# A change to a kernel

A Trainium2 kernel in Tile. Each change is traced through the code before it is run; then its result is given, and at the end why.

## The inputs

From the reference program:

~~~python
D_MODEL = 1024
BATCH = 1
SEQ = 1024
DEPTH = 2
DEC_BATCH = 8
DEC_SEQ = 1
PAST_LEN = 8192
PAGE_SIZE = 128
N_MIXERS = 2
N_CONV_LAYERS = (DEPTH + 1) // 2
N_RWKV_LAYERS = DEPTH // 2
N_META = 16
CONV_WIDTH = 31
CONV_BUF = CONV_WIDTH - 1
HEAD_SIZE = 64
N_HEADS = D_MODEL // HEAD_SIZE
D_FF = 4 * D_MODEL
DECAY_LORA = 64
AAA_LORA = 64
GATE_LORA = 128
RMS_EPS = 1e-6
LN_EPS = 1e-5
GN_EPS = 64e-5
L2_EPS = 1e-12
kernel_name = "hybrid_conformer_conv_rwkv7_step"
_drawn_inputs = setup_inputs
def setup_inputs(seed: int = 0) -> dict:
    key = jax.random.key(seed)
    ks = iter(jax.random.split(key, 64))
    D = D_MODEL
    NC = N_CONV_LAYERS
    NR = N_RWKV_LAYERS
    def nrm(shape, scale):
        return jax.random.normal(next(ks), shape, jnp.float32) * scale
    def uni(shape, lo, hi):
        return jax.random.uniform(next(ks), shape, jnp.float32, lo, hi)
    return {
        "x_prompt": nrm((BATCH, SEQ, D), 1.0),
        "x_sample": nrm((DEC_BATCH, DEC_SEQ, D), 1.0),
        "state_conv": nrm((NC, DEC_BATCH, CONV_BUF, D), 0.5),
        "state_shift": nrm((NR, DEC_BATCH, D), 1.0),
        "state_wkv": nrm((NR, DEC_BATCH, N_HEADS, HEAD_SIZE, HEAD_SIZE), 0.3),
        "meta_tokens": nrm((N_META, D), 1.0),
        "norm_mix": 1.0 + nrm((DEPTH, D), 0.05),
        "norm_mlp": 1.0 + nrm((DEPTH, D), 0.05),
        "norm_final": 1.0 + nrm((D,), 0.05),
        "conv_w_pw1": nrm((NC, D, 2 * D), D ** -0.5),
        "conv_b_pw1": nrm((NC, 2 * D), 0.02),
        "conv_w_dw": nrm((NC, CONV_WIDTH, D), CONV_WIDTH ** -0.5),
        "conv_b_dw": nrm((NC, D), 0.02),
        "conv_ln_g": 1.0 + nrm((NC, D), 0.05),
        "conv_ln_b": nrm((NC, D), 0.02),
        "conv_w_pw2": nrm((NC, D, D), D ** -0.5),
        "conv_b_pw2": nrm((NC, D), 0.02),
        "rwkv_x_mix": uni((NR, 6, D), 0.0, 1.0),
        "rwkv_w_r": nrm((NR, D, D), D ** -0.5),
        "rwkv_w_k": nrm((NR, D, D), D ** -0.5),
        "rwkv_w_v": nrm((NR, D, D), D ** -0.5),
        "rwkv_w_o": nrm((NR, D, D), D ** -0.5),
        "rwkv_w0": uni((NR, D), -3.0, 1.0),
        "rwkv_w1": nrm((NR, D, DECAY_LORA), 0.5 * D ** -0.5),
        "rwkv_w2": nrm((NR, DECAY_LORA, D), 0.5 * DECAY_LORA ** -0.5),
        "rwkv_a0": nrm((NR, D), 0.1),
        "rwkv_a1": nrm((NR, D, AAA_LORA), 0.5 * D ** -0.5),
        "rwkv_a2": nrm((NR, AAA_LORA, D), 0.5 * AAA_LORA ** -0.5),
        "rwkv_g1": nrm((NR, D, GATE_LORA), D ** -0.5),
        "rwkv_g2": nrm((NR, GATE_LORA, D), GATE_LORA ** -0.5),
        "rwkv_k_k": 0.85 + nrm((NR, D), 0.05),
        "rwkv_k_a": 1.0 + nrm((NR, D), 0.05),
        "rwkv_r_k": nrm((NR, N_HEADS, HEAD_SIZE), 0.1),
        "rwkv_gn_g": 1.0 + nrm((NR, D), 0.05),
        "rwkv_gn_b": nrm((NR, D), 0.02),
        "w_mlp_in": nrm((DEPTH, D, D_FF), D ** -0.5),
        "w_mlp_out": nrm((DEPTH, D_FF, D), D_FF ** -0.5),
    }
def setup_inputs(seed=0):
    import zlib
    import numpy as np
    out = dict(_drawn_inputs(seed))
    spreads = {}
    factors = {'conv_b_pw1': 2.681, 'conv_ln_b': 3.063, 'rwkv_gn_g': 3.55, 'rwkv_gn_b': 8.0}
    for name, (base, spread) in spreads.items():
        noise = np.random.default_rng([zlib.crc32(name.encode()), seed]).standard_normal(out[name].shape)
        drawn = base * np.exp(spread * noise) if base else spread * noise
        out[name] = __import__('jax').numpy.asarray(drawn.astype(out[name].dtype))
    for name, factor in factors.items():
        out[name] = (out[name] * factor).astype(out[name].dtype)
    return out
~~~

## The kernel

This version passes the check below. Parts that the changes do not touch are left out, as marked.

~~~python
from contextlib import ExitStack
from itertools import chain
import concourse.bass as bass
import concourse.tile as tile
from concourse import mybir
from concourse.masks import make_identity
F32 = mybir.dt.float32
F32R = mybir.dt.float32r
BF16 = mybir.dt.bfloat16
AF = mybir.ActivationFunctionType
ALU = mybir.AluOpType
AX = mybir.AxisListType
PSUM = bass.MemoryType.PSUM
P = 128
D = 1024
KT = D // P
DFF = 4096
META = 16
SEQ = 1024
DEC = 8
NP_TOK = META + SEQ
T = NP_TOK + DEC
CW = 31
CB = CW - 1
HS = 64
NCH = 1 + SEQ // HS
# ... lines 27 to 30 left out
CHUNKS = [(1, 4), (5, 4), (9, 4), (13, 4)]
N2 = 352
G2 = [(16, 328), (344, 352), (696, 352)]
GN = [(lo + i, min(128, n - i)) for lo, n in G2 for i in range(0, n, 128)]
GN_OF = [[i for i, (lo, n) in enumerate(GN) if a <= lo < a + w] for a, w in G2]
# ... lines 36 to 41 left out
def hybrid_step(tc, x_prompt, x_sample, state_conv, state_shift, state_wkv, meta_tokens,
# ... lines 43 to 52 left out
    with ctx:
        def pool(stack, name, bufs, **kw):
            return stack.enter_context(tc.tile_pool(name=name, bufs=bufs, reuse_waits="tile", **kw))
        consts = pool(ctx, "consts", 1)
        ident = consts.tile([P, P], F32, name="ident")
# ... lines 58 to 60 left out
        eps_t = consts.tile([P, 4], F32, name="eps_t")
# ... lines 62 to 72 left out
        d_y = dram.tile([T, D], F32, name="d_y")
        d_z = dram.tile([P, KT, T], F32, name="d_z")
# ... lines 75 to 77 left out
        d_lr = dram.tile([2, P, KT, 2, P], F32, name="d_lr")
# ... lines 79 to 108 left out
        cur = {}
        def open_tmp(stack, nmax, tag, bufs=3, **kw):
# ... lines 111 to 113 left out
        def stat(name, tag, bufs, w=None):
            return cur["stat"].tile([P, w or cur["n"]], F32, name=name, tag=tag, bufs=bufs)
        def open_weights(stack, raw_bufs, bufs, tag):
            if raw_bufs:
                cur["raw"] = pool(stack, f"wraw{tag}", raw_bufs)
            cur["wsp"] = pool(stack, f"wsp{tag}", 1)
            cur["bufs"] = bufs
        def split(hi, lo, src, eng_lo):
            nc.scalar.copy(hi, src)
            eng_lo.tensor_sub(lo, src, hi.bitcast(F32))
        def load_raw(src, shape, name):
            a, b = shape
            raw = cur["raw"].tile([P, 8 * P], F32, name=f"{name}_raw", tag="raw")
            nc.sync.dma_start(raw[:, :a * b].rearrange("p (a b) -> p a b", a=a), src)
            return raw
        def load_w(src, shape, name, eng_lo, tag="w", raw=None):
            a, b = shape
            if raw is None:
                raw = load_raw(src, shape, name)
            nb = cur["bufs"][tag]
            hi = cur["wsp"].tile([P, 8 * P], F32R, name=f"{name}_hi", tag=tag + "h", bufs=nb)
            lo = cur["wsp"].tile([P, 8 * P], F32R, name=f"{name}_lo", tag=tag + "l", bufs=nb)
# ... lines 136 to 146 left out
        def blocks_of(raw):
            return raw.rearrange("p (a b) -> p a b", a=KT)
        def col_stream(cols, ahead):
            raws = {}
            for i in range(len(cols)):
# ... lines 152 to 154 left out
                yield blocks_of(raws.pop(i))
        def mm3(ps, w, act, first, last):
            nc.tensor.matmul(ps, w[0], act[0], start=first, stop=False)
            nc.tensor.matmul(ps, w[1], act[0], start=False, stop=False)
            nc.tensor.matmul(ps, w[0], act[1], start=False, stop=last)
        def bank(name, tag="mm"):
            return cur[tag].tile([P, 512], F32, name=name, tag=tag)
# ... lines 162 to 171 stand in the diff
        def tt(name, tag):
            return cur["tmp"].tile([P, cur["n"]], F32, name=name, tag=tag)
        def mean_parts(src, n, name, square, tag="acc"):
            accs = []
# ... lines 176 to 189 left out
        def mean_bcast(accs, n, name):
            ps = bank(f"st_{name}", "x")
            for i, acc in enumerate(accs):
                nc.tensor.matmul(ps[:, :n], ones_d, acc[:, :n], start=i == 0, stop=i == len(accs) - 1)
            return ps
        def square_sums(n, name, place, engs, own=False):
            out, first = [], []
            def add(k, src):
                sq = place(k)
                nc.scalar.activation(sq, src, AF.Square)
                i = k % len(engs)
                if k >= KT - 2:
                    out.append(sq)
                elif k < len(engs):
                    (out if own else first).append(sq)
                else:
                    a = b = out[i][:, :n] if i < len(out) else None
                    if a is None:
                        out.append(stat(f"acc_{name}{i}", f"acc{i}", 1))
                        a, b = out[i][:, :n], first[i]
                    engs[i].tensor_add(a, b, sq)
            return add, out
        def rstd_of(ps, n, eps_i, name, tag="rs", bufs=2):
            sd = stat(f"sd_{name}", "sd", 1)
            nc.scalar.activation(sd[:, :n], ps[:, :n], AF.Sqrt, bias=eps_t[:, eps_i:eps_i + 1])
            rs = stat(f"rs_{name}", tag, bufs)
# ... lines 216 to 227 stand in the diff
            it = iter(gen)
            while True:
                with tc.high_priority(offset=offset):
                    try:
                        wait = next(it)
                    except StopIteration:
                        return
                yield wait
        def filler(points, *streams):
            its = [(chain.from_iterable(gens), n) for gens, n in streams]
# ... lines 238 to 250 left out
        def mlp(layer, groups, lag, eng_w, eng_h, fill=None, done=None):
# ... lines 252 to 254 left out
            def load_in(j):
                return load_col(w_in, j, f"wi{layer}_{groups[0][0]}_{j}", eng_w)
            def load_out(b):
                for i in range(2):
                    src = w_out[2 * b * P:(2 * b + 2) * P, i * 4 * P:(i + 1) * 4 * P].rearrange("(j p) c -> p j c", p=P)
                    yield load_w(src, (2, 4 * P), f"wo{layer}_{groups[0][0]}_{b}_{i}", eng_w)
            def inp(j, w, group):
                gn, hv, n, ah, al, rs, hid_pool = group
                if j % 2 == 0:
                    hid[gn, j // 2] = [hid_pool.tile([P, 2, cur["wide"]], F32R, name=f"h{q}{layer}{gn}_{j}", tag=f"h{q}") for q in "hl"]
                hh, hl = hid[gn, j // 2]
# ... lines 266 to 272 stand in the diff
            def out(b, i, w, group):
                gn, hv, n, ah, al, rs, hid_pool = group
                hh, hl = hid[gn, b]
                for m in range(4):
                    ps = bank(f"out{layer}_{b}_{gn}_{4 * i + m}")
                    for j in range(2):
                        mm3(ps[:, :n], [part[:, j, m * P:(m + 1) * P] for part in w], (hh[:, j, :n], hl[:, j, :n]), j == 0, j == 1)
                    with tc.high_priority(offset=HA):
                        nc.vector.tensor_add(hv[:, 4 * i + m, :], hv[:, 4 * i + m, :], ps[:, :n])
# ... lines 282 to 287 left out
            last = nj - 1
# ... lines 289 to 306 left out
        with ExitStack() as l0:
# ... lines 308 to 311 left out
            actp = [pool(l0, f"actp0{i}", 1) for i in range(2)]
# ... lines 313 to 324 left out
            def segments(g):
                c0, n = G0[g]
                out = []
                for c in range(0, n, P):
# ... lines 329 to 333 left out
                    lo, hi = max(a, META), min(b, NP_TOK)
# ... lines 335 to 353 left out
            def load_vecs(tiles):
                for i in tiles:
                    st = cur["raw"].tile([P, D], F32, name=f"stg{i}", tag="raw")[:, :P]
# ... lines 357 to 364 left out
                wst = cur["raw"].tile([P, D], F32, name="wst", tag="raw")[:CW, :]
# ... lines 366 to 435 left out
                sd = [decp.tile([P, D], F32, name=f"sdec{i}", tag="st", bufs=2)[:4 * CB, :] for i in range(2)]
# ... lines 437 to 522 left out
            def post(g):
# ... lines 524 to 529 left out
                hv = h[g][:, :, :n]
                ah, al, rs = mlp_in(actp[1], hv, n, 0, f"m0{g}", sums)
# ... lines 532 to 598 left out
        lm = ctx.enter_context(ExitStack())
        masks = pool(lm, "masks", 1)
# ... lines 601 to 606 left out
        def block_ind(w, name, view):
# ... lines 608 to 613 left out
            q = masks.tile([P, v.shape[1]], F32, name=name + "q")
            nc.vector.tensor_reduce(q, v, axis=AX.X, op=ALU.add)
            return q
        par32 = block_ind(32, "par32", lambda t: t.rearrange("p (b q) -> p q b", q=2))
        nmask = masks.tile([P, 32], F32, name="nmask")
        nc.vector.tensor_scalar(nmask, m_ar[:, :32], par32[:, 0:1], None, op0=ALU.mult)
        nc.vector.scalar_tensor_tensor(nmask, m_ar[:, 32:HS], par32[:, 1:2], nmask, op0=ALU.mult, op1=ALU.add)
        hsum = masks.tile([P, P], F32, name="hsum")
# ... lines 622 to 627 stand in the diff
        lw = ctx.enter_context(ExitStack())
        wk = pool(lw, "wk", 1, side="right")
        ld = ctx.enter_context(ExitStack())
        open_tmp(ld, N1, "1", 3, side="right")
        PB = [2 * p for p in range(KT)]
        hsel = masks.tile([P, PB[-1] + P], F32, name="hsel")
# ... lines 634 to 642 left out
        half = masks.tile([P, 2 * KT], F32, name="half")
        for i, b in enumerate(("w0", "a0")):
            nc.vector.tensor_scalar(half[:, i * KT:(i + 1) * KT], pvec[:, col[b]:col[b] + KT], 0.5, None, op0=ALU.mult)
        hvec = lambda b, p: half[:, (b == "a0") * KT + p:(b == "a0") * KT + p + 1]
        wc = masks.tile([P, KT, NCH], F32, name="wc")
        ddec = masks.tile([P, KT, 6, DEC], F32, name="ddec")
        negs = masks.tile([P, 2 * KT], F32, name="negs")
        for i, b in enumerate(("k_k", "k_a")):
            nc.vector.tensor_scalar(negs[:, i * KT:(i + 1) * KT], pvec[:, col[b]:col[b] + KT], -1.0, None, op0=ALU.mult)
        nvec = lambda b, p: negs[:, (b == "k_a") * KT + p:(b == "k_a") * KT + p + 1]
# ... lines 653 to 667 stand in the diff
        def second(parts, name):
            raw = lorap.tile([P, D], F32, name=name)
            for rows, src in parts:
                nc.sync.dma_start(raw[rows], src)
            return blocks_of(raw)
# ... lines 673 to 678 stand in the diff
            nm = lambda s, *a: f"{s}{g}" + "".join(f"_{x}" for x in a)
            hx = hnp.tile([P, KT, 1 + N1], F32, name=nm("hx"), tag="hx")
            if g == 0:
                nc.gpsimd.memset(hx[:, :, 0:1], 0.0)
                nc.sync.dma_start(hx[:, :, 1:1 + n], d_hn[:, :, :n])
            else:
                nc.sync.dma_start(hx[:, :, :1 + n], d_hn[:, :, c0 - 1:c0 + n])
            yield
            xx = hnp.tile([P, KT, N1], F32, name=nm("xx"), tag="xx")
            for k in range(KT):
# ... lines 689 to 716 stand in the diff
            for g in range(4):
                for p in range(KT):
                    yield "r", g, p
                    yield "v", g, p
# ... lines 721 to 734 left out
        def keys(g, fill):
            c0, n = G1[g]
            nm = lambda s, *a: f"{s}{g}" + "".join(f"_{x}" for x in a)
            mix = prep[g][0]
            act = [mix(2, k) for k in range(KT)]
            pn = bank(nm("pn"), "x")
            add_pn = lambda: None
            def to_pn(p, sq):
                return lambda: nc.tensor.matmul(pn[:, :n], head_sel(p), sq[:, :n], start=p == 0, stop=p == KT - 1)
            for p in range(KT):
                yield
                ps = proj(next(wrkv), act, n, nm("k", p), fill)
                k_ = pr.tile([P, N1], F32, name=nm("st", p), tag="st", bufs=2)
                nc.scalar.copy(k_[:, :n], ps[:, :n])
                nc.sync.dma_start(d_k[:, p, c0:c0 + n], k_[:, :n])
                sq = pr.tile([P, N1], F32, name=nm("sq", p), tag="rk", bufs=2)
                nc.scalar.activation(sq[:, :n], ps[:, :n], AF.Square, scale=vec("k_k", p))
                add_pn()
                add_pn = to_pn(p, sq)
            r16 = lorap.tile([P, N1], F32, name=nm("r16"), tag="lf")
            r16p = norm[g] = [lorap.tile([P, N1], F32R, name=nm("r16" + q), tag="r16" + q, bufs=2)[:, :n] for q in "hl"]
            add_pn()
            nc.vector.tensor_scalar(r16[:, :n], pn[:, :n], L2_EPS * L2_EPS, None, op0=ALU.max)
            nc.scalar.activation(r16[:, :n], r16[:, :n], AF.Sqrt)
            nc.vector.reciprocal(r16[:, :n], r16[:, :n])
            split(*r16p, r16[:, :n], nc.vector)
        carry = {"tail": lambda: None}
        def mixer_in(g, tick):
            c0, n = G1[g]
            npr = min(c0 + n, NP_TOK) - c0
            a0 = META if g == 0 else 0
            ch0, ncg = CHUNKS[g]
            nm = lambda s, *a: f"{s}{g}" + "".join(f"_{x}" for x in a)
            smask = hnp.tile([P, N1], F32, name=nm("smask"), tag="smask")
            nc.gpsimd.memset(smask, 1.0)
            nc.gpsimd.memset(smask[:, 0:1], 0.0)
# ... lines 771 to 777 stand in the diff
                    cur_, nxt = nxt, load(p + 1) if p + 1 < KT else None
                    yield p, cur_
            def mixed(i):
                return [mix(i, k) for k in range(KT)]
# ... lines 782 to 796 stand in the diff
                        nc.tensor.matmul(ps[:, npr:], w[:, j + 1, :], sps[:, k], start=False, stop=k == KT - 1)
                return ps
            lg = lorap.tile([P, N1], F32, name=nm("lg"), tag="lg")
            def decay_rate(ws):
                ps = narrow(ws, "wa")
                nc.scalar.activation(lwa[0][HALF[0], :n], ps[HALF[0]], AF.Tanh)
                nc.scalar.copy(lwa[1][HALF[1], :n], ps[HALF[1]])
            def gate(ws):
                ps = narrow(ws, "g")
                nc.scalar.activation(lg[:, :n], ps, AF.Tanh, scale=0.5)
# ... lines 807 to 828 left out
            def finish(p, rk, ab, vv):
                def trace():
# ... lines 831 to 874 left out
                    bv = t_("bv", p, "bv", 2)
# ... lines 876 to 882 left out
            late, later = (lambda: lambda: None), lambda: None
            for p, rk2 in ahead_of(fetch):
# ... lines 885 to 890 left out
                gt = t_("gt", p, "gt", 2)
# ... lines 892 to 895 left out
                for i, (t, b, nb, sign) in enumerate(((cum, "w", "w0", 0.5), (nav, "a", "a0", -0.5))):
                    pl = lora2(wa2, p, lwa[i], f"{b}{p}")
# ... lines 898 to 927 left out
                ab = pr.tile([P, 5, 4, HS], F32, name=nm("ab", p), tag="ab", bufs=2)
                for s in segs:
# ... lines 930 to 933 left out
                    nc.vector.tensor_mul(out(0), two(rk2[:, 0:3:2, :]), e)
                    nc.vector.tensor_mul(out(2), two(wa[:, :2, :]), cols(em, s).unsqueeze(2).broadcast_to([P, s[2], 2, s[3]]))
                if npr < n:
                    for i, src in enumerate((ex[:, 4, 1:1 + DEC], km[:, npr:n], nkk[:, npr:n], bb[:, npr:n])):
# ... lines 938 to 943 stand in the diff
                            pass
                        ks = keys(g + 1, both)
                        next(ks)
                    for _ in keys_of(p):
                        next(ks, None)
# ... lines 949 to 957 stand in the diff
            nc.gpsimd.memset(st["sv"][HALF[q], :, q, :], 0.0)
        xas = [wk.tile([P, KT, 2, P], F32, name=f"xa{i}") for i in range(2)]
        for t in xas:
            for q in range(2):
                nc.gpsimd.memset(t[HALF[1 - q], :, q, HS:], 0.0)
        def inverses(c, n):
            B = n * 32
            blocks = lambda d: d[c:c + n].rearrange("c k (e s) t -> (c k e) s t", s=32)
            ni = wk.tile([P, 32, 32], F32, name=f"ni{c}", tag="ni")[:B]
            nc.sync.dma_start(ni, blocks(d_n))
            yield 5
            for j in range(30, 0, -1):
                wd = 31 - j
                o = wk.tile([P, 256], F32, name=f"tt{c}_{j}", tag="tt")[:B, :j * wd].rearrange("p (s t) -> p s t", t=wd)
                nc.vector.tensor_mul(o, ni[:, :j, j:j + 1].broadcast_to([B, j, wd]), ni[:, j:j + 1, j + 1:].broadcast_to([B, j, wd]))
                nc.vector.tensor_add(ni[:, :j, j + 1:], ni[:, :j, j + 1:], o)
                if j % 4 == 0:
                    yield 1.5
# ... lines 976 to 981 stand in the diff
        flat = lambda t: t.rearrange("p k t -> p (k t)")
# ... lines 983 to 992 stand in the diff
                nc.sync.dma_start(xa[HALF[q], :, q, :], d_ab[c, HALF[q], :, 0, :])
            bk = w_([P, KT, P], "bk", c)
            nc.sync.dma_start(bk[HALF[0]], d_ab[c, HALF[0], :, 1, :])
            for i in range(2):
                nc.sync.dma_start(bk[HALF[1], :, i * HS:(i + 1) * HS], d_ab[c, HALF[1], :, 1, (1 - i) * HS:(2 - i) * HS])
            nr, no = w_([P, KT, 2, HS], "nr", c, bufs=2), w_([P, KT, 32], "no", c)
            p32 = w_([P, KT, 32], "p32", c, bufs=2)
# ... lines 1000 to 1005 left out
            for j in range(0, KT, 2):
# ... lines 1007 to 1010 left out
                pv = ps.rearrange("p (i q x) -> p i q x", i=2, q=2)
                for q in range(2):
                    r_k = HALF[1 - q]
                    nc.scalar.copy(no[Q[2 * q], j:j + 2, :], pv[Q[2 * q], :, q, 32:64])
                    nc.vector.tensor_mul(xa[r_k, j:j + 2, q, :HS], pv[r_k, :, q, :HS], mk[r_k, :, :HS])
                nc.vector.tensor_mul(nr[:, j:j + 2].rearrange("p i q x -> p (i q) x"),
                                     ps.rearrange("p (i x) -> p i x", x=P)[:, :, HS:],
                                     m_ar[:, HS:].unsqueeze(1).broadcast_to([P, 4, HS]))
                if j == 2:
                    yield RW[1]
            x32 = w_([P, KT, 32], "x32", c)
            nc.vector.transpose(flat(x32), flat(p32))
# ... lines 1023 to 1035 stand in the diff
            sv, uv = st["sv"], st["uv"]
            def quads(name, pairs, lhs, rhs):
                ps = bank(f"{name}{c}", "w")
                for p in range(KT):
# ... lines 1040 to 1072 left out
            _, pv = quads("po", up, lambda i, p: gg[Q[i], p, :], lambda i, p: p32[Q[i], p, :])
# ... lines 1074 to 1121 left out
            st["done"] = c
            yield RW[8]
        CHUNK_WAIT = sum(RW)
        def recurrence():
            for c in range(NCH):
                yield from chunk(c)
        RC = 0
        RE = 0
        NG = 0
# ... lines 1131 to 1136 stand in the diff
                w = next(rec)
                if w is None:
                    break
                st["credit"] -= w
            st["credit"] = min(st["credit"], 0)
        def decode_step():
            with ExitStack() as s:
                dk = pool(s, "dk", 1)
                for q in range(4):
                    pt = bank(f"pdd{q}", "x")
                    for i in range(2):
                        nc.tensor.transpose(pt[:6 * DEC, i * P:(i + 1) * P],
                                            ddec[:, 2 * q + i].rearrange("p i b -> p (i b)"), ident)
                    dst = tt(f"dst{q}", "t2")[:6 * DEC, :256]
                    nc.scalar.copy(dst, pt[:6 * DEC, :256])
                    nc.scalar.dma_start(d_dec.rearrange("i b d -> (i b) d")[:, q * 256:(q + 1) * 256], dst)
                    yield 3
                dq = dk.tile([P, 6, HS], F32, name="dq")
                nc.scalar.dma_start(dq, d_dec.rearrange("i b (h c) -> (b h) i c", c=HS))
                yield 6
                sa = dk.tile([P, HS], F32, name="sa")
                yd = dk.tile([P, HS], F32, name="yd")
# ... lines 1159 to 1169 stand in the diff
                    nc.vector.tensor_mul(t4, S, overv(2))
                    nc.vector.tensor_reduce(sa[:, vs], t4, axis=AX.X, op=ALU.add)
                    nc.vector.tensor_mul(S, S, overv(0))
                    nc.vector.tensor_mul(t4, overk(sa[:, vs]), overv(3))
                    nc.vector.tensor_add(S, S, t4)
                    nc.vector.tensor_mul(t4, overk(dq[:, 5, vs]), overv(1))
                    nc.vector.tensor_add(S, S, t4)
                    nc.vector.tensor_mul(t4, S, overv(4))
                    nc.vector.tensor_reduce(yd[:, vs], t4, axis=AX.X, op=ALU.add)
# ... lines 1179 to 1207 stand in the diff
                z = cur["eq"].tile([P, KH * P], F32, name=f"ez{i}_{hf}", tag="eq")
                for k in range(KH):
                    p = hf * KH + k
                    nc.scalar.activation(z[:, k * n:(k + 1) * n], pt[:, k * n:(k + 1) * n], AF.Identity, scale=vec("gn_g", p), bias=vec("gn_b", p))
# ... lines 1212 to 1262 stand in the diff
                    add(m, h1[:, m, :n])
                    fill()
            def final(g):
                lo, n = G2[g]
                hv = hl[g][:, :, :n]
                accs = mean_parts(hv, n, f"f{g}", True, "facc")
                yield 3
                for k in range(KT):
                    if k % 2:
                        nc.scalar.activation(hv[:, k, :], hv[:, k, :], AF.Copy, scale=vec("norm_final", k))
# ... lines 1273 to 1289 left out
                for j, i in enumerate(starts):
# ... lines 1291 to 1293 left out
                    ot = (outp if g < 2 else cur["raw"]).tile([P, D], F32, name=f"ot{g}_{i}", tag="raw")
                    for hf in range(2):
# ... lines 1296 to 1301 left out
                        else:
                            nc.vector.tensor_scalar(ot[:w, cs], pt[:w, :], ss[:w, j:j + 1], None, op0=ALU.mult)
# ... lines 1304 to 1308 left out
            def until(last):
                while st["done"] < last:
                    with tc.high_priority(offset=RE):
                        wait = next(rec)
# ... lines 1313 to 1319 stand in the diff
                hv = hl[g][:, :, :n]
                return (g, hv, n, *mlp_in(actp, hv, n, 1, f"m1{g}", sums), hidp)
# ... lines 1322 to 1330 stand in the diff
                    pass
            lw.close()
            outp = pool(l1, "outp", 1)
            cur["wide"] = max(n for lo, n in G2[1:])
            right = dict(side="right")
            residp2, actp2, hidp2 = pool(l1, "resid2", 2, **right), pool(l1, "actp2", 1, **right), pool(l1, "hidp2", 2, **right)
            fill, rest = filler(2 * KT, ([ng2], NGB))
            add, sums = sums_of(1)
            mixer_out(1, residp2, actp, fill, add)
# ... lines 1340 to 1345 left out
            add, sums = sums_of(2)
            mixer_out(2, residp2, actp2, fill, add)
            end = []
            def done(g):
# ... lines 1350 to 1365 left out
def kernel(**inputs):
# ... lines 1367 to 1371 left out
    for name in _INS:
        a = _np.ascontiguousarray(inputs[name])
        arrays[f"in_{name}_dram"] = a
        args.append(nc.dram_tensor(f"in_{name}_dram", a.shape, mybir.dt.from_np(a.dtype), kind="ExternalInput").ap())
    for i, (shape, dtype) in enumerate(_OUTS):
        dt = mybir.dt.from_np(_np.dtype(dtype))
        args.append(nc.dram_tensor(f"out_{i}_dram", shape, dt, kind="ExternalOutput").ap())
# ... lines 1379 to 1382 left out
~~~

## The check

Each version is built for the chip and then run in the instruction-level simulator with its race detector on. The run must end, and the outputs must be finite and agree with the reference within bounds. A version can fail by a data race, a semaphore race, a deadlock, NaN or inf, wrong values, a read of memory that it has not written, or a refusal by the build. The simulator fills memory that was never written with NaN and refuses most reads of bytes that still belong to an earlier tile. Tile gives a tile its slot at its first write; tiles of one tag take their slots in the order in which the code first writes them, while other ready work may be reordered; a deadlock over slots is found when the kernel is built. The race detector takes semaphore waits and drains, with what follows from them, as order. Queue order serves between TensorE's matmuls and transposes, except in the row-tile case below; on another engine it does not order a compute instruction's write after an earlier compute instruction's read, whatever the distance. It also counts as data races, when nothing orders them, two engines on one PSUM bank and 32-partition quadrant, reads included; two matmuls from different row tiles of one tiling mode into one bank and quadrant; and two Pool instructions in which different Q7 cores both read or both write the same 16 partitions, the cores being counted from each operand's start partition. A wait on an engine's compute instruction covers its earlier compute instructions. Most reads of SBUF or PSUM bytes last written under another tensor's name are refused, padding included.

## Change 1, to the kernel above

~~~diff
--- before.py
+++ after.py
@@ -162,10 +162,14 @@
         def dense(w, act, n, name, fill=None):
             ps = bank(f"ps_{name}")
             for k in range(KT):
-                mm3(ps[:, :n], (w[0][:, k, :], w[1][:, k, :]), (act[0][:, k, :n], act[1][:, k, :n]), k == 0, k == KT - 1)
+                mm3(ps[:, :n], (w[0][:, k, :], w[1][:, k, :]), [tile_of(part, k)[:, :n] for part in act], k == 0, k == KT - 1)
                 if fill and k == KT // 2 - 1:
                     fill()
             return ps
+        def tile_of(act, k):
+            return act[k] if isinstance(act, list) else act[:, k]
+        def new_acts(pl, name, nmax):
+            return [[pl.tile([P, nmax], F32R, name=f"{name}_{q}{k}", tag=f"act{q}{k}") for k in range(KT)] for q in "hl"]
         def new_act(pl, name, nmax, tag="act"):
             return (pl.tile([P, KT, nmax], F32R, name=f"{name}_h", tag=f"{tag}h"),
                     pl.tile([P, KT, nmax], F32R, name=f"{name}_l", tag=f"{tag}l"))
@@ -216,12 +220,19 @@
             nc.vector.reciprocal(rs[:, :n], sd[:, :n])
             return rs
         def mlp_in(pl, hv, n, layer, name, sums):
-            rs = rstd_of(mean_bcast(sums, n, name), n, 0, name, "rsm", 2)
-            ah, al = new_act(pl, name, cur["wide"])
+            late = []
+            def rs():
+                if not late:
+                    late.append(rstd_of(mean_bcast(sums, n, name), n, 0, name, "rsm", 2))
+                return late[0]
+            ah, al = (new_acts if layer else new_act)(pl, name, cur["wide"])
+            if not layer:
+                rs()
             for k in range(KT):
                 g = vec("norm_mlp", layer * KT + k)
-                nc.scalar.activation(ah[:, k, :n], hv[:, k, :], AF.Copy, scale=g)
-                nc.vector.scalar_tensor_tensor(al[:, k, :n], hv[:, k, :], g, ah[:, k, :n].bitcast(F32),
+                hi, lo = tile_of(ah, k), tile_of(al, k)
+                nc.scalar.activation(hi[:, :n], hv[:, k, :], AF.Copy, scale=g)
+                nc.vector.scalar_tensor_tensor(lo[:, :n], hv[:, k, :], g, hi[:, :n].bitcast(F32),
                                                op0=ALU.mult, op1=ALU.subtract)
             return ah, al, rs
         def ranked(offset, gen):
@@ -266,7 +277,7 @@
                 ps = dense(w, (ah, al), n, f"in{layer}_{j}_{gn}", fill)
                 with tc.high_priority(offset=HR):
                     r = tt(f"r{layer}_{j}_{gn}", "t1")
-                    nc.vector.scalar_tensor_tensor(r[:, :n], ps[:, :n], 0.0, rs[:, :n], op0=ALU.max, op1=ALU.mult)
+                    nc.vector.scalar_tensor_tensor(r[:, :n], ps[:, :n], 0.0, rs()[:, :n], op0=ALU.max, op1=ALU.mult)
                     s = tt(f"s{layer}_{j}_{gn}", "t2")
                     nc.scalar.activation(s[:, :n], r[:, :n], AF.Square)
                     split(hh[:, j % 2, :n], hl[:, j % 2, :n], s[:, :n], eng_h)
@@ -622,6 +633,7 @@
         nc.vector.memset(hsum, 0.0)
         for sl in HALF:
             nc.vector.memset(hsum[sl, sl], 1.0)
+        cur["raw"] = pool(lm, "wrawd", 5)
         cur["mm"] = pool(lm, "psum1", 4, space=PSUM)
         cur["x"] = pool(lm, "psx1", 1, space=PSUM)
         cur["w"] = pool(lm, "psw", 3, space=PSUM)
@@ -653,15 +665,14 @@
         omka = masks.tile([P, KT], F32, name="omka")
         nc.vector.tensor_scalar(omka, pvec[:, col["k_a"]:col["k_a"] + KT], -1.0, 1.0, op0=ALU.mult, op1=ALU.add)
         hnp = pool(ld, "hnp", 1)
-        cur["raw"] = pool(ld, "wrawd", 5)
-        wide = pool(ld, "wided", 2)
-        mixp = pool(ld, "mixp", 25)
+        wide = pool(ld, "wided", 4)
+        mixp = pool(ld, "mixp", 24)
         lorap = pool(ld, "lorap", 1)
         pr = pool(ld, "pr", 1)
-        def open_ep(stack, bufs, tag):
+        def open_ep(stack, tag, **bufs):
             for name in ("ey", "ebv", "egt", "eq"):
-                cur[name] = pool(stack, name + tag, bufs if name == "ey" else 1)
-        open_ep(ld, 1, "d")
+                cur[name] = pool(stack, name + tag, bufs.get(name, 1))
+        open_ep(ld, "d", ey=2)
         lwa = [lorap.tile([P, N1], F32, name=f"l{b}") for b in "wa"]
         for i, t in enumerate(lwa):
             nc.scalar.copy(t[HALF[1 - i]], hsel[HALF[1 - i], 0:1].broadcast_to([HS, N1]))
@@ -673,6 +684,23 @@
         wg2 = second([(slice(0, P), rwkv_g2[0])], "wg2")
         wa2 = second([(HALF[0], rwkv_w2[0]), (HALF[1], rwkv_a2[0])], "wa2")
         prep, norm = {}, {}
+        sst = cur["raw"].tile([P, D], F32, name="sst", tag="raw")
+        nc.scalar.dma_start(sst[:DEC, :], state_shift[0])
+        sps = masks.tile([P, KT, DEC], F32, name="sps")
+        def shift_in():
+            pv = bank("pss", "x")
+            for k in range(KT):
+                nc.tensor.transpose(pv[:, k * DEC:(k + 1) * DEC], sst[:DEC, k * P:(k + 1) * P], ident[:DEC, :DEC])
+            nc.scalar.copy(sps.rearrange("p k b -> p (k b)"), pv[:, :KT * DEC])
+        def shift_out(hx, npr):
+            so = cur["raw"].tile([P, D], F32, name="so", tag="raw")
+            for half in range(2):
+                pv = bank(f"pso{half}")
+                for q in range(4):
+                    nc.tensor.transpose(pv[:DEC + 1, q * P:(q + 1) * P], hx[:, half * 4 + q, npr:npr + DEC + 1], ident)
+                nc.scalar.copy(so[:DEC + 1, half * 512:(half + 1) * 512], pv[:DEC + 1, :])
+            nc.scalar.dma_start(o_shift_prompt[0], so[0:1, :])
+            nc.scalar.dma_start(o_shift_sample[0], so[1:DEC + 1, :])
         def prepare(g):
             c0, n = G1[g]
             npr = min(c0 + n, NP_TOK) - c0
@@ -689,28 +717,13 @@
                 (nc.gpsimd if k % 3 == 2 else nc.vector).tensor_sub(xx[:, k, :npr], hx[:, k, 0:npr], hx[:, k, 1:1 + npr])
                 yield
             if npr < n:
-                sst = cur["raw"].tile([P, D], F32, name="sst", tag="raw")
-                nc.scalar.dma_start(sst[:DEC, :], state_shift[0])
-                pv = bank("pv", "x")
-                for k in range(KT):
-                    nc.tensor.transpose(pv[:, k * DEC:(k + 1) * DEC], sst[:DEC, k * P:(k + 1) * P], ident[:DEC, :DEC])
-                sps = hnp.tile([P, KT, DEC], F32, name=nm("sps"), tag="sps")
-                nc.scalar.copy(sps.rearrange("p k b -> p (k b)"), pv[:, :KT * DEC])
                 nc.vector.tensor_sub(xx[:, :, npr:n], sps, hx[:, :, 1 + npr:1 + n])
-                so = cur["raw"].tile([P, D], F32, name="so", tag="raw")
-                for half in range(2):
-                    pv = bank(f"pso{half}", "x")
-                    for q in range(4):
-                        nc.tensor.transpose(pv[:DEC + 1, q * P:(q + 1) * P], hx[:, half * 4 + q, npr:npr + DEC + 1], ident)
-                    nc.scalar.copy(so[:DEC + 1, half * 512:(half + 1) * 512], pv[:DEC + 1, :])
-                nc.scalar.dma_start(o_shift_prompt[0], so[0:1, :])
-                nc.scalar.dma_start(o_shift_sample[0], so[1:DEC + 1, :])
             def mix(i, k):
                 t = mixp.tile([P, N1], F32, name=nm("mx", i, k), tag="mx")
                 nc.vector.scalar_tensor_tensor(t[:, :n], xx[:, k, :n], vec("x_mix", i * KT + k), hx[:, k, 1:1 + n],
                                                op0=ALU.mult, op1=ALU.add)
                 return t[:, :n]
-            prep[g] = mix, hx, sps if npr < n else None
+            prep[g] = mix, hx
         def blocks_used():
             for p in range(KT):
                 yield "k", 0, p
@@ -771,7 +784,7 @@
             nc.gpsimd.memset(smask[:, a0:a0 + ncg * HS].rearrange("p (c t) -> p c t", t=HS)[:, :, 0:1], 0.0)
             if npr < n:
                 nc.gpsimd.memset(smask[:, npr:n], 0.0)
-            mix, hx, sps = prep.pop(g)
+            mix, hx = prep.pop(g)
             def ahead_of(load):
                 nxt = load(0)
                 for p in range(KT):
@@ -782,15 +795,16 @@
             HK = KT // 2
             def narrow_w(i, name):
                 out = []
-                for hf in range(2):
-                    raw = wide.tile([P, D], F32, name=nm(name, hf) + "_raw", tag="wide")
-                    nc.sync.dma_start(blocks_of(raw), d_lr[i, :, hf * HK:(hf + 1) * HK].rearrange("p k s c -> p (k s) c"))
-                    out.append(blocks_of(raw))
+                for q in range(HK):
+                    raw = wide.tile([P, 4 * P], F32, name=nm(name, q) + "_raw", tag="wide")
+                    v = raw.rearrange("p (a b) -> p a b", a=4)
+                    nc.sync.dma_start(v, d_lr[i, :, 2 * q:2 * q + 2].rearrange("p k s c -> p (k s) c"))
+                    out.append(v)
                 return out
             def narrow(ws, name):
                 ps = bank(nm("p", name))[:, :n]
                 for k in range(KT):
-                    w, j = ws[k // HK], k % HK * 2
+                    w, j = ws[k // 2], k % 2 * 2
                     nc.tensor.matmul(ps, w[:, j, :], hx[:, k, 1:1 + n], start=k == 0, stop=False)
                     nc.tensor.matmul(ps[:, :npr], w[:, j + 1, :], hx[:, k, :npr], start=False, stop=k == KT - 1 and npr == n)
                     if npr < n:
@@ -938,6 +952,8 @@
                         dd(p, i, src)
                     dd(p, 5, vv[:, npr:n])
                 late = finish(p, rk, ab, vv)
+                if g == 3 and p == 2:
+                    shift_out(hx, npr)
                 if g < 3:
                     if p == 0:
                         for _ in ranked(PP, prepare(g + 1)):
@@ -949,9 +965,10 @@
             def tail():
                 later()
                 late()()
-                st["ready"] = CHUNKS[g][0] + 3
+                for c, k in ([(0, 1)] if g == 0 else []) + [(ch0, ncg)]:
+                    invs.append(inverses(c, k))
             carry["tail"] = tail
-        st = {"done": -1, "ready": -1, "credit": 0.0}
+        st = {"done": -1, "inv": -1, "credit": 0.0}
         for name, shape in (("sv", [P, KT, 2, HS]), ("uv", [P, KT, 2, HS])):
             st[name] = wk.tile(shape, F32, name=name)
         for q in range(2):
@@ -976,6 +993,7 @@
             nc.gpsimd.memset(ni.rearrange("p s t -> p (s t)")[:, 0:1024:33], 1.0)
             nc.sync.dma_start(blocks(d_p), ni)
             yield 1
+            st["inv"] = c + n - 1
         RW = [4.0, 2.4, 3.12, 5.0, 5.0, 1.28, 3.12, 0.8, 3.0]
         w_ = lambda shape, name, c, tag=None, bufs=1: wk.tile(shape, F32, name=f"{name}{c}", tag=tag or name, bufs=bufs)
         kv = lambda t: t.rearrange("p (k v) -> p k v", k=KT)
@@ -983,10 +1001,6 @@
         Q = [slice(32 * i, 32 * i + 32) for i in range(4)]
         chunks = {}
         def front(c):
-            if c == 0:
-                yield from inverses(0, 1)
-            if c % 4 == 1:
-                yield from inverses(c, 4)
             xa = xas[c % 2]
             for q in range(2):
                 nc.gpsimd.memset(xa[HALF[1 - q], :, q, :HS], 0.0)
@@ -1023,13 +1037,13 @@
             chunks[c] = xa, bk, nr, no, p32, x32, vt
             yield RW[2]
         def step(c):
-            if c < NCH and c <= st["ready"]:
+            if c < NCH and c <= st["inv"]:
                 if c not in fronts:
                     fronts[c] = front(c)
                 next(fronts[c], None)
         fronts = {}
         def chunk(c):
-            while c > st["ready"]:
+            while c > st["inv"]:
                 yield None
             yield from fronts.setdefault(c, front(c))
             xa, bk, nr, no, p32, x32, vt = chunks.pop(c)
@@ -1131,6 +1145,13 @@
         FN = 0
         PP = 0
         rec = ranked(RC, recurrence())
+        invs = []
+        def invert():
+            while invs:
+                wait = next(invs[0], None)
+                if wait is not None:
+                    return wait
+                invs.pop(0)
         def advance(wait, last):
             st["credit"] += wait
             while st["credit"] > 0 and st["done"] < last:
@@ -1159,11 +1180,11 @@
                 HV = HS // 16
                 s_in = state_wkv[0].rearrange("b h v k -> (b h) v k")
                 s_out = o_wkv_sample[0].rearrange("b h v k -> (b h) v k")
-                rows = lambda t: t[:, :HV * HS].rearrange("p (v k) -> p v k", k=HS)
+                rows = lambda t: t.rearrange("p (v k) -> p v k", k=HS)
                 for hv in range(HS // HV):
                     vs = slice(hv * HV, (hv + 1) * HV)
-                    S = rows(cur["ey"].tile([P, 4 * P], F32, name=f"Sdec{hv}", tag="ey"))
-                    t4 = rows(cur["eq"].tile([P, 4 * P], F32, name=f"t4{hv}", tag="eq"))
+                    S = rows(dk.tile([P, HV * HS], F32, name=f"Sdec{hv}", tag="S", bufs=2))
+                    t4 = rows(dk.tile([P, HV * HS], F32, name=f"t4{hv}", tag="t4"))
                     nc.sync.dma_start(S, s_in[:, vs, :])
                     overv = lambda i: dq[:, i:i + 1, :].broadcast_to([P, HV, HS])
                     overk = lambda t: t.unsqueeze(2).broadcast_to([P, HV, HS])
@@ -1179,29 +1200,19 @@
                     nc.sync.dma_start(s_out[:, vs, :], S)
                     yield 4
                 nc.scalar.dma_start(d_y[NP_TOK:].rearrange("b (h c) -> (b h) c", c=HS), yd)
-        def norm_gate(i):
-            lo, n = GN[i]
+        def norm_gate(units):
             KH, NH = KT // 2, KT
-            for hf in range(2):
-                ps_ = slice(hf * KH, (hf + 1) * KH)
-                y, bv, gt, sq = (cur[tag].tile([P, KH * P], F32, name=f"{tag}{i}_{hf}", tag=tag) for tag in ("ey", "ebv", "egt", "eq"))
-                nc.sync.dma_start(y[:n], d_y[lo:lo + n, hf * KH * P:(hf + 1) * KH * P])
-                yield 3
-                heads = lambda t: t[:n].rearrange("t (h v) -> t h v", v=HS)
-                ms = cur["eq"].tile([P, 2, NH], F32, name=f"ems{i}_{hf}", tag="ems")
-                over = lambda j: ms[:n, j].unsqueeze(2).broadcast_to([n, NH, HS])
-                nc.vector.tensor_reduce(ms[:n, 0], heads(y), axis=AX.X, op=ALU.add)
-                nc.vector.scalar_tensor_tensor(heads(y), over(0), -1.0 / HS, heads(y), op0=ALU.mult, op1=ALU.add)
-                nc.scalar.activation(sq[:n], y[:n], AF.Square)
-                yield 2
-                fm = lambda t: t[:, :KH * n].rearrange("p (k t) -> p k t", k=KH)
+            heads = lambda t, n: t[:n].rearrange("t (h v) -> t h v", v=HS)
+            fm = lambda t, n: t[:, :KH * n].rearrange("p (k t) -> p k t", k=KH)
+            behind = None
+            def load_rest(i, hf, y):
+                lo, n = GN[i]
+                bv, gt = (cur[tag].tile([P, KH * P], F32, name=f"{tag}{i}_{hf}", tag=tag) for tag in ("ebv", "egt"))
                 for t, src in ((bv, d_bv), (gt, d_g)):
-                    nc.sync.dma_start(fm(t), src[:, ps_, lo:lo + n])
-                nc.vector.tensor_reduce(ms[:n, 1], heads(sq), axis=AX.X, op=ALU.add)
-                nc.scalar.activation(ms[:n, 1], ms[:n, 1], AF.Sqrt, scale=1.0 / HS, bias=eps_t[:n, 2:3])
-                nc.vector.reciprocal(ms[:n, 1], ms[:n, 1])
-                nc.vector.tensor_mul(heads(y), heads(y), over(1))
-                yield 2.5
+                    nc.sync.dma_start(fm(t, n), src[:, hf * KH:(hf + 1) * KH, lo:lo + n])
+                return i, hf, y, bv, gt
+            def second_half(i, hf, y, bv, gt):
+                lo, n = GN[i]
                 pt = bank(f"yn{i}_{hf}", "w")
                 for k in range(KH):
                     nc.tensor.transpose(pt[:, k * n:(k + 1) * n], y[:n, k * P:(k + 1) * P], ident[:n, :n])
@@ -1212,51 +1223,79 @@
                 w = KH * n
                 nc.vector.tensor_add(z[:, :w], z[:, :w], bv[:, :w])
                 nc.vector.tensor_mul(z[:, :w], z[:, :w], gt[:, :w])
-                nc.sync.dma_start(d_z[:, ps_, lo:lo + n], fm(z))
-                yield 2.5
+                nc.sync.dma_start(d_z[:, hf * KH:(hf + 1) * KH, lo:lo + n], fm(z, n))
+            for i, hf in ((i, hf) for i in units for hf in range(2)):
+                while st["done"] < NEED[i]:
+                    yield 1
+                lo, n = GN[i]
+                y = cur["ey"].tile([P, KH * P], F32, name=f"ey{i}_{hf}", tag="ey")
+                nc.sync.dma_start(y[:n], d_y[lo:lo + n, hf * KH * P:(hf + 1) * KH * P])
+                if behind:
+                    behind = load_rest(*behind)
+                yield 3
+                ms = cur["eq"].tile([P, 2, NH], F32, name=f"ems{i}_{hf}", tag="ems")
+                sq = cur["eq"].tile([P, KH * P], F32, name=f"eq{i}_{hf}", tag="eq")
+                over = lambda j: ms[:n, j].unsqueeze(2).broadcast_to([n, NH, HS])
+                nc.vector.tensor_reduce(ms[:n, 0], heads(y, n), axis=AX.X, op=ALU.add)
+                nc.vector.scalar_tensor_tensor(heads(y, n), over(0), -1.0 / HS, heads(y, n), op0=ALU.mult, op1=ALU.add)
+                nc.scalar.activation(sq[:n], y[:n], AF.Square)
+                yield 2
+                nc.vector.tensor_reduce(ms[:n, 1], heads(sq, n), axis=AX.X, op=ALU.add)
+                nc.scalar.activation(ms[:n, 1], ms[:n, 1], AF.Sqrt, scale=1.0 / HS, bias=eps_t[:n, 2:3])
+                nc.vector.reciprocal(ms[:n, 1], ms[:n, 1])
+                nc.vector.tensor_mul(heads(y, n), heads(y, n), over(1))
+                yield 2
+                if behind:
+                    second_half(*behind)
+                    yield 2.5
+                behind = i, hf, y
+            behind = load_rest(*behind)
+            yield 4
+            second_half(*behind)
+            yield 2.5
         NEED = [min(-(-(lo + n - META) // HS), NCH - 1) for lo, n in GN]
-        def after(last, gen):
-            while st["done"] < last:
-                yield 1
-            yield from gen
         def norm_gates(gs):
-            return ranked(NG, chain.from_iterable(after(NEED[g], norm_gate(g)) for g in gs))
+            return ranked(NG, norm_gate(gs))
         ng0 = norm_gates(GN_OF[0])
         PACE = [0, 2.0, 2.0, 2.0]
         def tick(g, slow):
+            invert()
             advance(PACE[g] * slow, NCH - 1)
             next(ng0, None)
-        with tc.manual_schedule(engines={nc.tensor.engine}):
+        in_order = lambda: tc.manual_schedule(engines={nc.tensor.engine})
+        with in_order():
+            shift_in()
+            for _ in prepare(0):
+                pass
+            for _ in keys(0, lambda: None):
+                pass
             for g in range(4):
-                if g == 0:
-                    for _ in prepare(0):
-                        pass
-                    for _ in keys(0, lambda: None):
-                        pass
                 mixer_in(g, lambda slow=1.0: tick(g, slow))
             carry["tail"]()
+            while invert():
+                pass
             advance(CHUNK_WAIT * NCH, NEED[GN_OF[0][-1]])
             for _ in ng0:
                 pass
         ld.close()
         with ExitStack() as l1:
-            open_weights(l1, 5, {"w": 5}, "f")
             open_tmp(l1, N2, "2", 3)
+            actp = pool(l1, "actp1", 1)
+            open_weights(l1, 0, {"w": 5}, "f")
             residp = pool(l1, "resid1", 1)
-            actp = pool(l1, "actp1", 1)
             hidp = pool(l1, "hidp1", 2)
-            open_ep(l1, 2, "f")
+            open_ep(l1, "f", ey=2)
             hl = {}
-            NGA, NGB, FA, FB = 262.15, 45.48, 1.57, 40
+            NGA, NGB, FA, FB = 180, 45.48, 1.5, 40
             def mixer_out(g, residp, actp, fill, add):
                 lo, n = G2[g]
                 h1 = hl[g] = residp.tile([P, KT, cur["wide"]], F32, name=f"h1_{g}", tag="h")
                 nc.sync.dma_start(h1[:, :, :n], d_h[:, :, lo:lo + n])
-                z = new_act(actp, f"z{g}", cur["wide"])
+                z = new_acts(actp, f"z{g}", cur["wide"])
                 for p in range(KT):
                     t = tt(f"zr{g}{p}", "t1")
                     nc.sync.dma_start(t[:, :n], d_z[:, p, lo:lo + n])
-                    split(z[0][:, p, :n], z[1][:, p, :n], t[:, :n], nc.vector)
+                    split(z[0][p][:, :n], z[1][p][:, :n], t[:, :n], nc.vector)
                 for m in range(KT):
                     ps = dense(load_col(rwkv_w_o[0], m, f"wo{g}_{m}", nc.gpsimd), z, n, f"oo{g}_{m}", fill)
                     nc.vector.tensor_add(h1[:, m, :n], h1[:, m, :n], ps[:, :n])
@@ -1313,7 +1352,7 @@
                     yield wait
             def sums_of(g):
                 n = G2[g][1]
-                return square_sums(n, f"m1{g}", lambda k: cur["tmp"].tile([P, cur["n"]], F32, name=f"sq{g}_{k}", tag="sq", bufs=3)[:, :n],
+                return square_sums(n, f"m1{g}", lambda k: cur["tmp"].tile([P, cur["n"]], F32, name=f"sq{g}_{k}", tag="t2")[:, :n],
                                    (nc.gpsimd, nc.vector))
             def group(g, actp, hidp, sums):
                 n = G2[g][1]
@@ -1322,9 +1361,9 @@
             ng2 = norm_gates(GN_OF[2])
             fill, rest = filler(2 * KT + MLP_POINTS,
                                 ([until(NCH - 1)], FA * CHUNK_WAIT * (NCH - 1 - st["done"])),
-                                ([decode_step(), norm_gates(GN_OF[1]), ng2], NGA))
+                                ([decode_step()], 82), ([norm_gates(GN_OF[1]), ng2], NGA))
             add, sums = sums_of(0)
-            with tc.manual_schedule(engines={nc.tensor.engine}):
+            with in_order():
                 mixer_out(0, residp, actp, fill, add)
                 mlp(1, [group(0, actp, hidp, sums)], 2, nc.gpsimd, nc.vector, fill)
                 for _ in rest:
~~~

### Trace

1. The hunks in order.
- `dense`, `tile_of`, `new_acts`: activations become 16 tiles with tags `acth0`..`actl7`.
- `mlp_in`, `inp`: `rs` becomes a closure, run late for layer 1; bank "x", tags "sd", "rsm".
- `wrawd` (5 slots) moves from `ld` to `lm`; `wided` 2→4 with half-size tiles; `mixp` 25→24; `open_ep` gives `ey=2`.
- `sst`, `sps`, `shift_in`, `shift_out` leave `prepare`; `pso` banks move from "x" to "mm".
- `narrow_w`, `narrow`: four weight tiles, new indices.
- `tail`, `inverses`, `front`, `step`, `chunk`, `invert`: `st["ready"]` becomes `st["inv"]`.
- `decode_step`: `S` and `t4` move to `dk`.
- `norm_gate`: pipelined over tags "ey", "ebv", "egt", "eq".
- `l1`: no raw pool of its own, pool order changed, `sq` on tag "t2", three filler streams.

2. `narrow_w`. Does the indexing still match? `d_lr[i, :, 2q:2q+2]` gives (k s) = 4 blocks of 128, equal to `[P, 4 * P]`. k=0: `ws[0]`, j=0; k=3: `ws[1]`, j=2; k=7: `ws[3]`, j=2, j+1=3. All in range. Four slots of 2 KiB hold one weight set, half the earlier 2 × 4 KiB per set layout in count but the same 8 KiB.

3. `shift_in`. `sst[:DEC]` is written by the DMA and read only as `sst[:DEC, ...]`. Eight transposes fill columns 0..63 of `pv`, on 128 partitions; the ScalarE copy reads `pv[:, :64]` into `sps`. This is traced before `prepare(0)`, so `sps` is written before `prepare(3)` and `narrow` read it. `sst` holds one raw slot and waits only on the first TensorE instructions of the block.

4. `shift_out` at g=3, p=2. Is `hx` still group 3's? Tag "hx" has one slot and `prepare(g + 1)` runs only `if g < 3`, so nothing replaces it. Columns `npr..npr+8` are the last prompt token and 8 decode tokens, inside `:1 + n` with n = npr+8. Can `so` starve on "raw" while `col_stream` holds prefetched weights? The old `prepare(3)` took two raw tiles in the same stream, and at g=3 the readers of the held slots that precede it in TensorE order free them; the `ahead` value is left out. The `pso` banks are evacuated by ScalarE alone. How many "mm" banks are held at p=2 is left out; both are short-lived.

5. `mixp` at 24. `keys` writes 8 tiles of `mix(2, k)`, `mixed(i)` 8 each for "r" and "v": 24 live when `keys(g + 1)` is interleaved. That fits exactly for r, v of g and k of g+1, since k of g finishes in the previous group. When group g+1's r tiles are written, r of g has to be fully read; the calls of `mixed` are left out. With `blocks_used` ending each group's r and v before the next group's, the slot frees on earlier TensorE work.

6. Inverses. `tail` of g=0 appends `inverses(0, 1)` and `inverses(1, 4)`. One generator yields 1 + 7 + 1 = 9 times (j = 28, 24, …, 4); the tenth `next` sets `st["inv"]`, pops it and starts the next. `yield 1` precedes the assignment and follows the `d_p` DMA, so `chunk(c)` and `step(c)` trace no `front` before `d_p[c]` is written. `d_n` is written by `late()()` just above the append. `ni` has one slot, released after its own `d_p` store, which depends on no chunk. All waits are nonzero, so `while invert()` drains to `st["inv"]` = 16 = NCH-1. `invs` is bound before any tail runs.

7. `norm_gate` slots, units u0, u1, u2. y0, y1 take both "ey" slots. y2's load waits for the transposes in `second_half(u0)`, traced at the end of trip 1, earlier. `load_rest(u1)` in trip 2 needs the single "ebv" and "egt" slots, read last in `second_half(u0)`. Tag "eq" order: sq0, sq1, z0, sq2, z1; z0 waits on the reduce of sq1, traced before it; sq2 waits on z0's store. `behind` is a 3-tuple at `load_rest` and a 5-tuple at `second_half` on every trip and in the tail. `pt[:, :4n]` ≤ 512; z, bv and gt are written and read on `:KH * n`.

8. Generator boundaries. GN has nine units: three per group. `ng0` drains after `advance` reaches NEED[2] = ceil(328/64) = 6. In `l1`, `norm_gates(GN_OF[1])` ends its tail before `ng2` starts in the chain. `ng2` unit 8 covers rows 952..1047 of `d_y`, with decode rows 1040.. written by the last line of `decode_step`, now a separate stream. Could unit 8's load be traced first? It needs `st["done"]` ≥ 16. `decode_step` totals 4×3 + 6 + 16×4 = 82, its budget exactly, and the final DMA needs one further `next`. The gate stream's 180 covers group 1 (6×9.5 − 2.5 + 6.5 = 61) plus spins; unit 8 comes after a further 35.5. `filler` is left out; `for _ in rest` follows. The recurrence budget of 1.5× ends it no later than about two thirds through the points. Group 1 ends around chunk 11, units 6 and 7 need chunks 13 and 15, so unit 8 may start soon after chunk 16, before decode ends.

9. Testing step 8 with numbers. With done = 6, spin costs 1 per yield. Fraction f of points: chunks done at least about 6 + 15f, gate credit 180f. Units 3, 4, 5 need ceil(456/64)=8, 10, 11: f = 0.13, 0.27, 0.33, credit 24, 48, 60. Unit 3 ends at about 24+17=41; unit 4 starts at 48; unit 5 at 67; group 1 ends at 67+19+6.5 ≈ 92. Units 6, 7, 8 need 13 (f=0.47, credit 84), 15 (f=0.6, 108), 16 (f=0.67, 120). Unit 6 starts at 92, unit 7 at about 109, unit 8 at about 128, f ≈ 0.71, at the latest. `decode_step` at f = 0.71 has spent 58 of 82: its `d_y[NP_TOK:]` store is not yet traced. Unit 8's load of rows 952..1047 is then traced first, and no gate exists for decode: NEED tests only `st["done"]`. The old chain put `decode_step()` ahead of both. The old figures agree with pacing by credit: 262.15 − 82 ≈ 180. This count rests on even pacing and on `st["done"]` near 6; a larger `done` only moves unit 8 earlier.

10. Consequence. Dependencies follow trace order, so the load precedes the store and reads rows 1040..1047 of `d_y`, which no printed line wrote earlier; the chunks end at row META+SEQ = 1040. Those rows hold NaN. Running the recurrence slower than estimated would close this; FA=1.5 is printed.

11. Remaining places. `sq` on "t2": k=0,1 are held until the adds at k=2,3; k=6,7 until the late `rs()` in the first `inp`, before `s` takes "t2" (3 slots); `dst` tiles of decode take the third. `rs()` is traced before the first `s`. `acts` tags are reused from z after the `wo` matmuls. Space: `S` 2 KiB and `t4` 1 KiB are added, the raw pool only moves; the total cannot be formed.

12. Forecast. Steps 2–7 and 11 close. Step 9 finds unit 8 loading `d_y[lo:lo + n]` before the decode store under even pacing, with `filler` unseen. The unwritten rows should show as NaN in the sample outputs; a refusal of the read is the alternative.

Verdict before the run: it produces NaN or inf (chance of passing: 42 in 100).

### Result

The version produced NaN or inf.

~~~text
NonfiniteError: d_y_79 has 4096 nan elements, 8.333333333333332%
~~~

## Trying a fix

Steps 8 to 10 found this fault: `d_y_79` with 4096 NaN at 8.333% is a read of 96 × 512 elements, half of unit 8 (rows 952 to 1047), whose 8 decode rows × 512 columns were loaded before `decode_step` traced its `d_y[NP_TOK:]` store.

~~~diff
--- before.py
+++ after.py
@@ -1229,4 +1229,6 @@
                     yield 1
                 lo, n = GN[i]
+                if lo + n > NP_TOK:
+                    yield from dstep
                 y = cur["ey"].tile([P, KH * P], F32, name=f"ey{i}_{hf}", tag="ey")
                 nc.sync.dma_start(y[:n], d_y[lo:lo + n, hf * KH * P:(hf + 1) * KH * P])
@@ -1360,7 +1362,8 @@
                 return (g, hv, n, *mlp_in(actp, hv, n, 1, f"m1{g}", sums), hidp)
             ng2 = norm_gates(GN_OF[2])
+            dstep = decode_step()
             fill, rest = filler(2 * KT + MLP_POINTS,
                                 ([until(NCH - 1)], FA * CHUNK_WAIT * (NCH - 1 - st["done"])),
-                                ([decode_step()], 82), ([norm_gates(GN_OF[1]), ng2], NGA))
+                                ([dstep], 82), ([norm_gates(GN_OF[1]), ng2], NGA))
             add, sums = sums_of(0)
             with in_order():
~~~

Unit 8 alone exceeds `NP_TOK`, so its load is traced only once the shared decode generator has ended, whichever stream advanced it last; no spin can hang on an unspent budget. `decode_step` takes no "ey", "ebv", "egt" or "eq" slot, so a held `behind` cannot block it. The remaining risks are the left-out `filler`, decode work traced inside the ranked gates, the unformed SBUF total, and a fault in the later groups that the NaN hid. Chance of passing: 77 in 100.

The patched version passed the check.

The run confirms that unit 8's load finds the decode rows written once `yield from dstep` precedes it; the patched version was not run on a chip. The patch cures the fault. From unit 8's turn on, the gate stream also advances what remains of `decode_step`, yield by yield, through `ranked(NG, ...)` and on that stream's budget, while decode's own stream may still advance the same generator. The left-out `filler` stays unseen, and the run does not show how much of decode that was.

## Why change 1 failed

The deciding rule: Tile draws dependencies in trace order, so a load traced before its producer does not wait for it. In the earlier kernel `decode_step()` stood first in the chain that also held the gates, so its last line, the store to `d_y[NP_TOK:]`, was traced before any gate load in `l1`. A chip would be harmed too (not run): the load would take stale DRAM bytes for the eight decode rows, and `o_y_sample` would be wrong.

The trace in hindsight. Step 9 decided it: NEED tests only `st["done"]`, and unit 8 starts no later than near credit 128 of 180, when decode has spent no more than about 58 of 82. Step 2's "half the earlier 2 × 4 KiB per set layout in count" is false: four tiles are twice two. Step 8's "Group 1 ends around chunk 11" disagrees with step 9's credit 92, which is past chunk 13. The message names `d_y_79`, earlier than step 12's "sample outputs". Step 9 guessed even pacing in the unseen `filler`; steps 4, 5, 6 and 10 rested on left-out lines. The patched version keeps `mixp` at 24 and the raw, "mm" and "t2" use, so those slots and the space build.

To carry over. When a chain of generators is split into parallel filler streams, list each DRAM range that the earlier generator stores and a later one loads, and check that a gate, a place in one chain or a drain of the producer puts every store to those rows before the load in the trace, since Tile orders a load only after stores already traced.
